# A change to a kernel

A Trainium2 kernel in raw Bass for eight cores. Each change is traced through the code before it is run; then its result is given, and at the end why.

## The inputs

From the reference program:

~~~python
D_MODEL = 4096
BATCH = 1
SEQ = 8192
DEPTH = 1
PLE_DIM = 256
HEAD_DIM = 64
ATTN_WIDTH = D_MODEL // 2
N_Q_HEADS = ATTN_WIDTH // HEAD_DIM
GQA_GROUP = 8
N_KV_HEADS = N_Q_HEADS // GQA_GROUP
KV_WIDTH = N_KV_HEADS * HEAD_DIM
WINDOW = 128
BLOCK = 128
POOL_WINDOWS = (2, 4, 8, 16)
N_POOL_GROUPS = 4
POOL_WIDTH = D_MODEL // 2
POOL_GROUP_DIM = POOL_WIDTH // N_POOL_GROUPS
IN_WIDTH = ATTN_WIDTH + 2 * KV_WIDTH + POOL_WIDTH + 2 * D_MODEL
D_FF = 11008
CONV_WIDTH = 3
RMS_EPS = 1e-6
MASK_VALUE = -1e30
kernel_name = "hybrid_swa_sink_pool_convffn_ple"
def setup_inputs(seed: int = 0) -> dict:
    key = jax.random.key(seed)
    ks = jax.random.split(key, 24)
    f32 = jnp.float32
    def w(k, shape, fan_in):
        return jax.random.normal(k, shape, f32) * (fan_in ** -0.5)
    def gain(k, n):
        return 1.0 + 0.05 * jax.random.normal(k, (DEPTH, n), f32)
    return {
        "x": jax.random.normal(ks[0], (BATCH, SEQ, D_MODEL), f32),
        "p": jax.random.normal(ks[1], (DEPTH, BATCH, SEQ, PLE_DIM), f32),
        "norm_mix_pre": gain(ks[2], D_MODEL),
        "w_in": w(ks[3], (DEPTH, D_MODEL, IN_WIDTH), D_MODEL),
        "attn_sinks": jax.random.normal(ks[4], (DEPTH, N_Q_HEADS), f32),
        "w_pool": w(ks[5], (DEPTH, N_POOL_GROUPS, POOL_GROUP_DIM, POOL_GROUP_DIM), POOL_GROUP_DIM),
        "pool_scale": 1.0 + 0.1 * jax.random.normal(ks[6], (DEPTH, POOL_WIDTH), f32),
        "w_branch_attn": w(ks[7], (DEPTH, ATTN_WIDTH, D_MODEL), ATTN_WIDTH),
        "w_branch_pool": w(ks[8], (DEPTH, POOL_WIDTH, D_MODEL), POOL_WIDTH),
        "w_out": w(ks[9], (DEPTH, D_MODEL, D_MODEL), D_MODEL),
        "norm_mix_post": gain(ks[10], D_MODEL),
        "norm_ffn_pre": gain(ks[11], D_MODEL),
        "w_up": w(ks[12], (DEPTH, D_MODEL, 2 * D_FF), D_MODEL),
        "conv_w": w(ks[13], (DEPTH, CONV_WIDTH, 2 * D_FF), CONV_WIDTH),
        "conv_b": 0.01 * jax.random.normal(ks[14], (DEPTH, 2 * D_FF), f32),
        "w_down": w(ks[15], (DEPTH, D_FF, D_MODEL), D_FF),
        "norm_ffn_post": gain(ks[16], D_MODEL),
        "norm_ple_gate": gain(ks[17], D_MODEL),
        "w_ple_gate": w(ks[18], (DEPTH, D_MODEL, D_MODEL), D_MODEL),
        "w_ple": w(ks[19], (DEPTH, PLE_DIM, D_MODEL), PLE_DIM),
        "norm_ple_post": gain(ks[20], D_MODEL),
    }
~~~

## The kernel

This version passes the check below. Parts that the changes do not touch are left out, as marked.

~~~python
import numpy as np
from contextlib import ExitStack
import concourse.bass as bass
import concourse.mybir as mybir
from concourse.bass_utils import run_bass_kernel_spmd
F32 = mybir.dt.float32
BF16 = mybir.dt.bfloat16
AF = mybir.ActivationFunctionType
ALU = mybir.AluOpType
D = 4096
NCH = 32
DFF = 11008
NFF = 86
TOK = 1024
NE = 1026
NP = 342
HALO = 134
NH = TOK + HALO
NHP = 386
EO = HALO - 2
T0 = EO - 128
NU = 1044
NUP = 348
UO = EO - 18
KW = T0 + 1280
COL_K, COL_V, COL_U, COL_GA, COL_GP = 2048, 2304, 2560, 4608, 8704
EPS = 1e-6
N_CORES = 8
POOL_WINDOWS = (2, 4, 8, 16)
N_BF = 14
RING0 = 184320
ARENA = RING0 + 2048 * N_BF
NRES = 76
NDIR = 33
XP = 256
XROW = XP + TOK
NSTREAM = NFF - NRES
def kf(ks, f):
    return [(k, f) for k in ks]
K32 = list(range(32))
K16 = list(range(16))
def up_order():
    return list(range(NRES, NFF)) + list(range(NDIR)) + list(range(NDIR, NRES))
# ... lines 44 to 60 left out
P1 = [30, 31] + list(range(22, 30)) + list(range(22))
P2 = list(range(28, 32)) + list(range(28))
# ... lines 63 to 78 left out
    dn = [[(k, 2 * g + j) for k in down_order(g) for j in (0, 1)] for g in range(16)]
# ... lines 80 to 85 left out
BLOCKS = {"wdnh": 4, "wpl0": 6, "wpl": 2}
def nblocks(name):
    return BLOCKS.get(name, 8)
def slab_table():
    seq, at, pos = [], {}, {}
    def seg(key, name, n):
        at.setdefault(key, len(seq))
        p0 = pos.get(name, 0)
        pos[name] = p0 + n
        seq.extend((name, p0 + i) for i in range(n))
# ... lines 96 to 115 left out
    for f in range(2, 32):
        seg(("o", f), "wout", 4)
    for j in range(NFF):
        seg(("up", j), "wup", 8)
    for g in range(14):
        seg(("dn", g), "wdn", 21)
        seg(("dnh", g), "wdnh", 1)
    at[("dn", 14)] = at[("dn", 15)] = len(seq)
    for i in range(21):
        seq.extend([("wdn", 14 * 21 + i), ("wdn", 15 * 21 + i)])
    seq.extend([("wdnh", 14), ("wdnh", 15)])
    seg(("pg", 0), "wg", 12)
    seg(("pl", 0), "wpl0", 1)
    for f in range(3, 32):
        seg(("pg", f), "wg", 4)
        seg(("pl", f), "wpl", 1)
    at["end"] = len(seq)
    return seq, at
def GATE_ORDER(f):
    return ("ga", "ya", "gp", "yp") if f > 0 else ("ga", "gp", "yp", "ya")
def bank_table():
    out, n, alt = {}, [0, 0], [0]
    def put(key, p=None):
        if p is None:
            p = alt[0]
            alt[0] ^= 1
        n[p] += 1
        out[key] = (p, n[p])
    def pool(gi):
        for j in range(4):
            put(("pw", 4 * gi + j))
# ... lines 147 to 170 left out
SLABS, AT = slab_table()
GRP = bank_table()
def end_of(key):
    n = {"k": 4, "u": 4, "pw": 2, "q": 4, "ga": 4, "gp": 4, "ya": 2, "yp": 2, "pg": 4, "pl": 1, "dn": 22, "up": 8,
         "o": 4}[key[0]]
    if key in (("o", 0), ("o", 1)):
        return AT[("o", 0)] + 8
    if key == ("pg", 0):
        return AT[key] + 12
    if key[0] == "dn" and key[1] >= 14:
        return AT[key] + 44
    return AT[key] + n
def third_unit(f, t):
    if f < 2:
        return None
    at_ = {2: 0, 4: 1, 7: 2, 10: 3, 12: 4, 15: 5, 18: 6, 20: 7, 23: 8}
    u = at_.get(12 * (f % 2) + t)
    return None if u is None else 9 * (f // 2 - 1) + u
UNITS = 72
def unit(n):
    u = n % 9
    return n // 9, u // 2, (u % 2 if u < 8 else None)
def down_slab(g, pos):
    if g >= 14:
        return AT[("dn", g)] + 2 * (pos // 4) + g - 14
    return AT[("dn", g)] + pos // 4
# ... lines 197 to 214 left out
    def dies(s):
        return down_slab(15, max(order.index(2 * s), order.index(2 * s + 1))) + 1
# ... lines 217 to 233 left out
def h2_homes():
    r = {i: s for w, i, s, f in pass2_loads() if w == "r"}
    return [43, 44] + [r[2 * m] for m in range(2, 16)]
def last_tenants():
    return {s: (w, i) for w, i, s, f in pass2_loads() if s not in h2_homes()}
def urgent():
    return {f[1] for w, i, s, f in pass2_loads() if f[0] == "st"}
def pass3_slots():
    t = last_tenants()
    order = sorted(t, key=lambda s: (t[s][0] == "x", t[s][1]))
    return order[:8], order[8:]
def after_pass():
    t = last_tenants()
    return [t[s][1] for s in pass3_slots()[0] if t[s][0] == "x"]
def pass3_order():
    t = last_tenants()
    stay = {P2[t[s][1]]: s for s in pass3_slots()[1]}
    have_r = list(range(24, 32))
    first = [c for c in have_r if c in stay]
    second = [c for c in stay if c not in have_r]
    third = [c for c in have_r if c not in stay]
    return first + second + third + [c for c in range(24) if c not in stay], stay
# ... lines 256 to 278 left out
    def put(key, b):
        b = b if b < 38 else b - 5
        if b >= 40:
            n.setdefault(b, (nstream + 45 - b) // 6 if b < 46 else 1)
        n[b] = n.get(b, 0) + 1
        out[key] = (b, 16 * n[b])
# ... lines 285 to 302 left out
LAND = landings()
V_BANK = (6, 7, 0, 1, 2)
def build_nc():
    nc = bass.Bass("TRN2", target_bir_lowering=False, dynamic_dma_scratch_size=4096)
    P = plans()
    uo = up_order()
    do = [down_order(g) for g in range(16)]
    def din(name, shape, dt=F32):
        return nc.dram_tensor(name, list(shape), dt, kind="ExternalInput").ap()
    def dscr(name, shape, dt=F32):
        return nc.dram_tensor(name, list(shape), dt, kind="Internal").ap()
# ... lines 314 to 326 left out
    out_d = nc.dram_tensor("out", [NCH, 128, TOK], F32, kind="ExternalOutput").ap()
# ... lines 328 to 335 left out
    with st:
        def sb(name, shape, dt):
            return st.enter_context(nc.sbuf_tensor("sb_" + name, list(shape), dt))
        def sem(name):
            return st.enter_context(nc.semaphore("s_" + name))
        def sems(name, n):
            return [sem(f"{name}{i}") for i in range(n)]
        arena = sb("arena", [128, ARENA // 2], BF16)
        gains = sb("gains", [128, 6, NCH], F32)
# ... lines 345 to 356 left out
        ps = st.enter_context(nc.psum_tensor("ps", [128, 8, 512], F32))
        def av(off, n, dt):
            nb = n * (4 if dt == F32 else 2)
            assert off % 4 == 0 and nb % 4 == 0 and off + nb <= ARENA, (off, nb)
            v = arena[:, off // 2:(off + nb) // 2]
            return v.bitcast(F32) if dt == F32 else v
        def avs(off, count, n, dt):
            nb = n * (4 if dt == F32 else 2)
            return [av(off + i * nb, n, dt) for i in range(count)]
        wbf = avs(RING0, N_BF, 1024, BF16)
        SZ_H0 = NCH * NH * 2
        SZ_E = NE * 2
        SL = NE * 4
        h0 = avs(0, NCH, NH, BF16)
        O_AT = SZ_H0
        at = avs(O_AT, 16, NE, BF16)
        O_PO = O_AT + 16 * SZ_E
        po = avs(O_PO, 16, NE, BF16)
        O_T = O_PO + 16 * SZ_E
        kd = avs(O_T, 4, KW, BF16)
        O_V = O_T + 4 * KW * 2
        vt = avs(O_V, 10, 576, BF16)
        vtall = av(O_V, 5760, BF16)
        O_E = O_V + 10 * 1152
# ... lines 381 to 384 left out
        O_SG = O_E + 6208 + 8192
        SGA = [av(O_T, NE, F32), av(O_V, NE, F32)]
        SGP = [av(O_SG, NE, F32), av(O_V + 4104, NE, F32)]
        MST = avs(O_E, 2, NE, BF16)
# ... lines 389 to 400 left out
        O_S = NCH * SZ_E
# ... lines 402 to 405 left out
        sq1 = avs(O_S + 27 * SL, 2, TOK, BF16)
        h1p = avs(0, NCH, NE, BF16)
# ... lines 408 to 410 left out
        O_AH = NRES * 2048
# ... lines 412 to 421 left out
        h2p = [av(4096 * h2_homes()[i // 2] + 2048 * (i % 2), TOK, BF16) for i in range(NCH)]
        sq2 = avs(41 * 4096, 2, TOK, BF16)
        SG = [slot[38], slot[39]]
# ... lines 425 to 427 left out
        pTt = avs(40 * 4096, 2, TOK, BF16)
# ... lines 429 to 431 left out
        X1 = {i: slot1[s] for part in L1 for w, i, s, f in part if w == "x"}
        RR1 = {i: rs1[P1[i] % 8] for i in range(2, 10)}
        RR1.update({i: (late1[s - 28] if s >= 28 else slot1[s]) for part in L1 for w, i, s, f in part if w == "r"})
        X2 = {i: slot[s] for w, i, s, f in L2 if w == "x"}
# ... lines 436 to 443 left out
        s_p = sems("p_in", 2)
# ... lines 445 to 458 left out
        s_pe = sem("slab_used")
# ... lines 460 to 467 left out
        s_sqrt = sem("sqrt_act")
# ... lines 469 to 478 left out
        s_h = sem("h_act")
        s_gelu = sem("gelu_act")
        s_const = sem("const_dve")
        s_h0 = sem("h0_dve")
        s_rstd = sem("rstd_dve")
        s_kd = sem("kd_dve")
        s_hacc = sem("head_acc_dve")
        s_rstdT = sem("rstd_tokens_dve")
        s_mx = sem("mx_dve")
        s_msk = sem("mask_dve")
        s_at = sem("at_dve")
        s_qf = sem("third_read")
        s_mgd = sem("merged_dve")
        s_x = sem("x_dve")
        s_lx = sem("x1_dve")
        s_conv_done = sem("conv_dve")
        s_prod = sem("prod_dve")
        s_r3 = sem("r3_dve")
        s_chain = sem("chain_dve")
        s_acc = sem("acc_dve")
        s_free = sems("set_read", 2)
        s_pair = sems("pair_read", 4)
        def s3(ap):
            return ap.rearrange("p (h n) -> p h n", h=3)
        def s2(ap):
            return ap.rearrange("p (h n) -> p h n", h=2)
        def set_done(e, key):
            p, n = GRP[key]
            e.wait_ge(s_free[p], n)
        def bank3(key):
            return 3 * GRP[key][0]
        def psum3(key, w=NP):
            return ps[:, bank3(key):bank3(key) + 3, 0:w]
        PAIR, npair = {}, [0, 0, 0, 0]
        def put_pair(key, q):
            npair[q] += 1
            PAIR[key] = (q, npair[q])
# ... lines 516 to 526 left out
        def psum2(key):
            q = PAIR[key][0]
            return ps[:, 2 * q:2 * q + 2, :]
        def pair_done(e, key):
            q, n = PAIR[key]
            e.wait_ge(s_pair[q], n)
        stream = [(g, k) for g in range(15) for k in do[g] if k >= NRES]
        def landed(e, key):
            b, n = LAND[key]
            e.wait_ge(s_in[b], n)
# ... lines 537 to 539 left out
        XST = {key: (n % 10, 16 * (n // 10 + 1)) for n, key in enumerate(xorder)}
        LST = {c: (c % 4, 16 * (c // 4 + 1 + (c % 4 < 2))) for c in range(30)}
        R3ST = {f: (f % 8, 16 * (f // 8 + 1 + (4 if f % 8 < 6 else 3))) for f in range(24)}
        def x_stored(e, p, i):
            b, n = XST[(p, i)]
            e.wait_ge(s_xst[b], n)
# ... lines 546 to 548 left out
        def stored_a(e, i):
            q, n = a_stored[i]
            e.wait_ge(s_ao[q], n)
        def up_index(i):
            return uo.index(i)
        def tensor(t):
            def slab(s):
                t.wait_ge(s_w[s % N_BF], 16 * (s // N_BF + 1))
                return wbf[s % N_BF]
            def take(key):
                p, n = GRP[key]
                if n > 1:
                    t.wait_ge(s_free[p], n - 1)
                return 3 * p
            def take_pair(key):
                q, n = PAIR[key]
                if n > 1:
                    t.wait_ge(s_pair[q], n - 1)
                return 2 * q
            def chunk(s0, ns, b0, npc, pw, rhs, before=None):
                for i in range(ns):
                    w = slab(s0 + i)
                    nb = nblocks(SLABS[s0 + i][0])
                    for q in range(nb):
                        k = 8 * i + q
                        if before is not None:
                            before(k)
                        for h in range(npc):
                            mm = t.matmul(out=ps[:, b0 + h, 0:pw], lhsT=w[:, q * 128:(q + 1) * 128], rhs=rhs(k, h),
                                          start=(k == 0), stop=(k == 8 * ns - 9 + nb))
                    mm.then_inc(s_pe, 1)
                    yield i
            def run(steps):
                for _ in steps:
                    pass
# ... lines 584 to 595 left out
                def kq(kt, h, dst, q0, w):
                    return t.matmul(out=dst, lhsT=kd[j][64 * h:64 * h + 64, T0 + 128 * kt:T0 + 128 * kt + 128],
                                    rhs=atall[64 * h:64 * h + 64, 2 * p:2 * p + 2, q0:q0 + w], start=True, stop=True)
# ... lines 599 to 614 left out
                def v1(kt, h):
                    o = 128 * j + (0 if h else 64)
                    return vt[kt][:, o:o + 128]
# ... lines 618 to 635 left out
            def attention(n):
                if n is None:
                    return
                if n >= 2:
                    values(n - 2)
                if n < UNITS and unit(n)[2] != 1:
                    scores(n)
# ... lines 643 to 710 left out
            for f in range(16):
                if f == 0:
                    t.wait_ge(s_sqrt, 1)
                if f == 1:
                    t.wait_ge(s_kd, 4)
# ... lines 716 to 720 left out
            def rhs_e(k, h):
                return h0[k][:, EO + h * NP:EO + (h + 1) * NP]
# ... lines 723 to 776 left out
                          skip_group_check=True)
            mm.then_inc(s_penorm, 1)
            bu = [bank3(("up", 0, 0)), bank3(("up", 0, 1))]
            take(("up", 0, 0))
            take(("up", 0, 1))
            t.wait_ge(s_sqrt, 2)
            for i in range(8):
                w = slab(AT[("up", 0)] + i)
                for q in range(8):
                    n, j = 4 * i + q // 2, q % 2
                    if j == 0:
                        t.wait_ge(s_halo, 1 if n < 16 else 3)
                        t.wait_ge(s_h, 2 * n + 1)
                    if n == 0:
                        t.wait_ge(s_x, j + 1)
                    for h in range(3):
                        mm = t.matmul(out=ps[:, bu[j] + h, 0:NP], lhsT=w[:, q * 128:(q + 1) * 128],
                                      rhs=h1p[n][:, h * NP:(h + 1) * NP], start=(n == 0), stop=(n == 31))
                    if q == 7:
                        mm.then_inc(s_pe, 1)
                    if j == 1:
                        t.wait_ge(s_h, 2 * n + 2)
                        for h in range(2):
                            mm = t.matmul(out=ps[:, 6 + h, :], lhsT=ones_b[:], rhs=sq1[n % 2][:, h * 512:(h + 1) * 512],
                                          start=(n == 0), stop=(n == 31))
# ... lines 802 to 858 left out
            pair_done(t, ("d", 28))
            for h in range(2):
                mm = t.matmul(out=ps[:, h, :], lhsT=ones_f[:], rhs=acce[:, h * 512:(h + 1) * 512], start=True, stop=True)
            mm.then_inc(s_penorm, 1)
            t.wait_ge(s_sqrt, 4)
            for f in range(3):
                take_pair(("g", f))
            for i in range(12):
                w = slab(AT[("pg", 0)] + i)
                for q in range(8):
                    n, f = (8 * i + q) // 3, (8 * i + q) % 3
                    if f == 0:
                        t.wait_ge(s_h, 64 + 2 * n + 1)
                    if n == 0 and f > 0:
                        t.wait_ge(s_x, 33 + f)
                    for h in range(2):
                        mm = t.matmul(out=ps[:, 2 * f + h, :], lhsT=w[:, q * 128:(q + 1) * 128],
                                      rhs=h2p[n][:, h * 512:(h + 1) * 512], start=(n == 0), stop=(n == 31))
                    if q == 7:
                        mm.then_inc(s_pe, 1)
                    if f == 2:
                        if n == 0:
                            t.wait_ge(s_x, 36)
                        t.wait_ge(s_h, 64 + 2 * n + 2)
                        for h in range(2):
                            mm = t.matmul(out=ps[:, 6 + h, :], lhsT=ones_b[:], rhs=sq2[n % 2][:, h * 512:(h + 1) * 512],
                                          start=(n == 0), stop=(n == 31))
                        mm.then_inc(s_pesq, 1)
            t.wait_ge(s_sqrt, 5)
            for q in range(2):
                t.wait_ge(s_p[q], 16)
            w = slab(AT[("pl", 0)])
            for f in range(3):
                b0 = take_pair(("p", f))
                for k in range(2):
                    q = 2 * f + k
                    for h in range(2):
                        mm = t.matmul(out=ps[:, b0 + h, :], lhsT=w[:, q * 128:(q + 1) * 128],
                                      rhs=pTt[k][:, h * 512:(h + 1) * 512], start=(k == 0), stop=(k == 1))
                mm.then_inc(s_pe if f == 2 else s_pepl, 1)
            for f in range(3, 32):
                b0 = take_pair(("g", f))
                run(chunk(AT[("pg", f)], 4, b0, 2, 512, lambda k, h: h2p[k][:, h * 512:(h + 1) * 512]))
                b0 = take_pair(("p", f))
                run(chunk(AT[("pl", f)], 1, b0, 2, 512, lambda k, h: pTt[k][:, h * 512:(h + 1) * 512]))
            t.wait_ge(s_acc, 93)
            pair_done(t, ("p", 31))
            pair_done(t, ("g", 31))
            pair_done(t, ("p", 30))
            pair_done(t, ("g", 30))
            for h in range(2):
                mm = t.matmul(out=ps[:, h, :], lhsT=ones_f[:], rhs=accf[:, h * 512:(h + 1) * 512], start=True, stop=True)
            mm.then_inc(s_penorm, 1)
        def scalar(a):
            def sqrt(dst, src):
                return a.activation(out=dst, in_=src, func=AF.Sqrt, bias=epst[:])
            for c in range(NCH):
                landed(a, ("xh", c))
                if c >= 3:
                    a.wait_ge(s_hacc, c - 2)
                a.activation(out=sqh[c % 2] if c else acch, in_=xh[c % 9], func=AF.Square).then_inc(s_sq, 1)
            a.wait_ge(s_pe, 4)
            a.activation(out=s3(kraw), in_=ps[:, 3:6, 0:NHP], func=AF.Copy).then_inc(s_raw, 1)
            a.wait_ge(s_pev, 1)
            for n in (2, 3, 4, 0, 1):
# ... lines 924 to 929 left out
            a.wait_ge(s_hsum, 1)
            sqrt(s3(rstd_b[:, 0:NH]), ps[:, 0:3, 0:NHP]).then_inc(s_sqrt, 1)
            a.wait_ge(s_hsum, 2)
            sqrt(rstdT[:, 0:9], ps[:, 6, 0:9])
            a.activation(out=rstdT[0:2, 9:10], in_=ps[0:2, 6, 9:10], func=AF.Sqrt, bias=epst[0:2, :]).then_inc(s_sqrtT, 1)
            a.wait_ge(s_sink, 16)
            a.activation(out=esink[:], in_=esink[:], func=AF.Exp).then_inc(s_esink, 1)
            a.wait_ge(s_rstdT, 1)
            a.wait_ge(s_raw, 6)
            for i in range(10):
# ... lines 940 to 942 left out
                a.activation(out=vt[i][0:m, 0:512].rearrange("p (j n) -> p j n", j=4)[:, :, 64:128],
                             in_=vraw[i // 2][0:m, 256 * (i % 2):256 * (i % 2) + 256].rearrange("p (j n) -> p j n", j=4),
                             func=AF.Copy, scale=rstdT[0:m, i:i + 1]).then_inc(s_v, 1)
            def pool_maps(gi, js=range(4)):
                for j in js:
                    f = 4 * gi + j
                    if j % 2 == 0:
                        a.wait_ge(s_pepw, 2 * gi + j // 2 + 1)
                    else:
                        a.wait_ge(s_pe, (AT[("pw", 3, j // 2)] if gi == 3 else AT[("pw", gi)] + j // 2) + 1)
                    if f == 0:
                        a.wait_ge(s_small, 32)
                    p = GRP[("pw", f)][0]
                    a.activation(out=s3(po[f]), in_=psum3(("pw", f)), func=AF.Copy,
                                 scale=pscale[:, f:f + 1]).then_inc(s_free[p], 1)
            for f in range(16):
                if f % 4 == 1 and f > 4:
                    pool_maps(f // 4 - 1)
            def weights(n):
                p, tt, s = unit(n)
                b0 = (3, 5)[n % 2]
                a.wait_ge(s_pes, n + 1)
                if n >= 3:
                    a.wait_ge(s_pepv, n - 2)
                if tt < 4:
                    a.activation(out=s2(Et[n % 3]), in_=ps[:, b0:b0 + 2, :], func=AF.Exp, scale=0.125).then_inc(s_exp, 1)
                else:
                    a.activation(out=s2(Ex), in_=ps[:, b0:b0 + 2, 0:8], func=AF.Exp, scale=0.125).then_inc(s_exp, 1)
            def out_of_bank(n):
                p, tt, s = unit(n)
# ... lines 973 to 987 left out
            def attention(n):
                if n is None:
                    return
                if n >= 2:
                    out_of_bank(n - 2)
                if n < UNITS:
                    weights(n)
# ... lines 995 to 1002 left out
            def gate(s, f):
# ... lines 1004 to 1009 left out
                if s[0] == "g":
# ... lines 1011 to 1014 left out
                    dst = (SGA if s == "ga" else SGP)[f % 2]
                    a.activation(out=dst, in_=dst, func=AF.Sigmoid).then_inc(s_sig, 1)
                if s == "ga" and 1 <= f <= 30:
                    a.wait_ge(s_mgd, f)
# ... lines 1019 to 1024 left out
            def halo1(f):
                i = POS1[f]
                return a.activation(out=Rh[:, 2 * i:2 * i + 2], in_=ps[:, bank3(("o", f)), 0:2], func=AF.Copy,
                                    scale=gains[:, 1, f:f + 1])
            for f in range(32):
                a.wait_ge(s_pe, end_of(("o", f)))
                src = psum3(("o", f))
                if f < 30:
                    if f >= 8:
                        a.wait_ge(s_rst[f % 8], 16 * (f // 8))
                    a.activation(out=s3(rs1[f % 8]), in_=src, func=AF.Copy).then_inc(s_rcopy, 1)
                    halo1(f)
                if f >= 2:
# ... lines 1038 to 1040 left out
                    sq.then_inc(s_free[GRP[("o", f)][0]], 1)
                    a.wait_ge(s_rcopy, f + 1)
                    a.dma_start(out=R1_d[f], in_=rs1[f % 8][:, 2:NE]).then_inc(s_rst[f % 8], 16)
                else:
                    sq.then_inc(s_lastsq, 1)
                    halo1(f).then_inc(s_rcopy, 1)
            a.wait_ge(s_penorm, 1)
            sqrt(s2(rpost[:, 2:NE]), ps[:, 6:8, :])
            sqrt(rpost[:, 0:2], ps[:, bank3(("o", 30)), 400:402]).then_inc(s_sqrt, 1)
            for i in range(NCH):
                c = P1[i]
                a.wait_ge(s_x, i + 1)
                a.activation(out=h1p[i][:, 2:NE], in_=X1[i][:, 2:NE], func=AF.Copy,
                             scale=gains[:, 2, c:c + 1]).then_inc(s_h, 1)
                if i >= 2:
                    a.wait_ge(s_pesq, i - 1)
                a.activation(out=sq1[i % 2], in_=X1[i][:, 2:NE], func=AF.Square).then_inc(s_h, 1)
                if i < 2:
                    a.dma_start(out=x1_d[c], in_=X1[i][:, 2:NE]).then_inc(s_lst[i], 16)
            a.wait_ge(s_pesq, 32)
            sqrt(s2(rstd_b[:, 2:NE]), ps[:, 6:8, :])
            sqrt(rstd_b[:, 0:2], ps[:, bank3(("up", 0, 0)), 400:402]).then_inc(s_sqrt, 1)
            nst = [0]
            def store_a(j):
                i = uo[j]
                if not NDIR <= i < NRES:
                    a.wait_ge(s_prod, j + 1)
                    q = nst[0] % 2
                    nst[0] += 1
                    a.dma_start(out=a_d[i], in_=aout[q]).then_inc(s_ao[q], 16)
            def store_x1(c):
                a.wait_ge(s_lx, c + 1)
                a.dma_start(out=x1_d[c], in_=slot1[c % 4][:, 2:NE]).then_inc(s_lst[c % 4], 16)
            def gelu(j):
                a.wait_ge(s_conv_done, 2 * j + 1)
                if j >= 2:
                    a.wait_ge(s_prod, j - 1)
                a.activation(out=gact[j % 2], in_=cv[0], func=AF.Gelu_apprx_tanh).then_inc(s_gelu, 1)
            for j in range(NFF):
                gelu(j)
# ... lines 1081 to 1086 left out
                a.wait_ge(s_ao[q], 16 * ((NFF - NRES + NDIR + 1 - q) // 2))
            for f in range(28):
                a.wait_ge(s_pe, end_of(("dn", f // 2)))
                src = psum2(("d", f))
                if f >= 2:
                    a.wait_ge(s_rst2[f % 2], 16 * (f // 2))
                a.activation(out=s2(r2s[f % 2]), in_=src, func=AF.Copy).then_inc(s_rcopy, 1)
                if f >= 2:
                    a.wait_ge(s_acc, 31 + f - 1)
                a.activation(out=s2(sqe if f else acce), in_=src, func=AF.Square).then_inc(s_pair[PAIR[("d", f)][0]], 1)
                a.wait_ge(s_rcopy, 32 + f + 1)
                a.dma_start(out=R2_d[f], in_=r2s[f % 2]).then_inc(s_rst2[f % 2], 16)
            a.wait_ge(s_pe, end_of(("dn", 14)))
            a.wait_ge(s_acc, 31 + 27)
            for f in range(28, 32):
                a.activation(out=s2(sqlast[f - 28]), in_=psum2(("d", f)), func=AF.Square).then_inc(s_lastsq, 1)
            for q in range(2):
                a.wait_ge(s_rst2[q], 16 * 14)
            a.activation(out=s2(r2s[0]), in_=psum2(("d", 28)), func=AF.Copy).then_inc(s_pair[PAIR[("d", 28)][0]], 1)
            a.wait_ge(s_penorm, 2)
            sqrt(s2(rstd_b[:, 0:TOK]), ps[:, 0:2, :]).then_inc(s_sqrt, 1)
            def store_x(p, i, dst, src):
                b, n = XST[(p, i)]
                if n > 16:
                    a.wait_ge(s_xst[b], n - 16)
                a.dma_start(out=dst, in_=src).then_inc(s_xst[b], 16)
            for i in range(NCH):
                c = P2[i]
                a.wait_ge(s_x, 32 + i + 1)
                a.activation(out=h2p[i], in_=X2[i], func=AF.Copy, scale=gains[:, 4, c:c + 1]).then_inc(s_h, 1)
                if i >= 2:
                    a.wait_ge(s_pesq, 32 + i - 1)
                a.activation(out=sq2[i % 2], in_=X2[i], func=AF.Square).then_inc(s_h, 1)
                if i in urgent():
                    store_x(2, i, x2_d[c], X2[i])
            a.wait_ge(s_pesq, 64)
            sqrt(s2(rstd_b[:, 0:TOK]), ps[:, 6:8, :]).then_inc(s_sqrt, 1)
            for i in after_pass():
                store_x(2, i, x2_d[P2[i]], X2[i])
            def sigmoid(f):
                pair_done(a, ("g", f))
                a.activation(out=SG[f % 2], in_=SG[f % 2], func=AF.Sigmoid).then_inc(s_sig, 1)
            def square3(f):
                pair_done(a, ("p", f))
                if f >= 2:
                    a.wait_ge(s_acc, 62 + f - 1)
                a.activation(out=sqf if f else accf, in_=r3s[f % 8], func=AF.Square).then_inc(s_rsq, 1)
                if f < 24:
                    a.dma_start(out=R3_d[f], in_=r3s[f % 8]).then_inc(s_rst[f % 8], 16)
# ... lines 1136 to 1142 left out
            a.wait_ge(s_penorm, 3)
            sqrt(s2(rstd_b[:, 0:TOK]), ps[:, 0:2, :]).then_inc(s_sqrt, 1)
            for i in range(NCH):
                a.wait_ge(s_x, 64 + i + 1)
                store_x(3, i, out_d[P3[i]], X3[i])
            for b in range(10):
                a.wait_ge(s_xst[b], max(n for (bb, n) in XST.values() if bb == b))
        def vector(v):
            nchain = [0]
            def link(ins):
                nchain[0] += 1
                ins.then_inc(s_chain, 1)
                v.wait_ge(s_chain, nchain[0])
            def accumulate(acc, sq, n):
                v.tensor_tensor(out=acc, in0=acc, in1=sq, op=ALU.add).then_inc(s_acc, 1)
                v.wait_ge(s_acc, n)
            def recip(w):
                return v.reciprocal(out=rstd_b[:, 0:w], in_=rstd_b[:, 0:w])
# ... lines 1161 to 1164 left out
            for c in range(NCH):
                landed(v, ("xh", c))
                v.tensor_scalar(out=h0[c], in0=xh[c % 9], scalar1=gains[:, 0, c:c + 1], scalar2=None,
                                op0=ALU.mult).then_inc(s_h0, 1)
                if c:
                    v.wait_ge(s_sq, c + 1)
                    v.tensor_tensor(out=acch, in0=acch, in1=sqh[c % 2], op=ALU.add).then_inc(s_hacc, 1)
                    v.wait_ge(s_hacc, c)
            v.wait_ge(s_sqrt, 1)
            recip(NH).then_inc(s_rstd, 1)
            v.wait_ge(s_sqrtT, 1)
# ... lines 1176 to 1178 left out
            def kd_half(j, src):
                p0 = 64 * (j % 2)
                v.memset(ap=kd[j][:, NH:KW], constant=0.0)
                v.tensor_tensor(out=s3(kd[j][p0:p0 + 64, 0:NH]), in0=src[p0:p0 + 64], in1=s3(rstd_b[p0:p0 + 64, 0:NH]),
                                op=ALU.mult).then_inc(s_kd, 1)
            v.wait_ge(s_raw, 1)
            kd_half(0, s3(kraw))
# ... lines 1186 to 1190 left out
            for f in range(16):
                gi = f // 4
                v.wait_ge(s_pe, end_of(("u", f)))
                v.tensor_tensor(out=s3(ut), in0=psum3(("u", f), NUP), in1=s3(rstd_b[:, UO:UO + NU]),
                                op=ALU.mult).then_inc(s_free[GRP[("u", f)][0]], 1)
                set_done(v, ("u", f))
                cur, width, i = ut, 1, 0
# ... lines 1198 to 1213 left out
            def masked(n):
                p, tt, s = unit(n)
                v.wait_ge(s_exp, n + 1)
                if tt < 4:
                    e, mk = Et[n % 3], mask[:, 1 if tt == 0 else 0, :]
                else:
                    e, mk = Ex, maskt[:]
                v.tensor_tensor(out=e, in0=e, in1=mk, op=ALU.mult).then_inc(s_msk, 1)
            def divided(n):
                p, tt, s = unit(n)
                if s == 0:
                    return
                g, w = 5 * p + tt, (256 if tt < 4 else 2)
                r, x = rt[g % 2][:, 0:2 * w], nt[g % 2][:, 0:2 * w]
                v.wait_ge(s_den, n + 1)
                link(v.reciprocal(out=r, in_=r))
                v.tensor_tensor(out=atall[:, 2 * p:2 * p + 2, 256 * tt:256 * tt + w], in0=s2(x), in1=s2(r),
                                op=ALU.mult).then_inc(s_at, 1)
            def attention(n):
                if n is None:
                    return
                if n >= 2:
                    divided(n - 2)
                if n < UNITS:
                    masked(n)
            def third(f, h, last, dst):
                if h < 2:
                    v.wait_ge(s_third, 2 * f + h + 1)
                else:
                    v.wait_ge(s_pe, last)
                v.tensor_tensor(out=dst[:, h * NP:(h + 1) * NP], in0=ps[:, (3 * f + h) % 2, 0:NP],
                                in1=rstd_b[:, EO + h * NP:EO + (h + 1) * NP], op=ALU.mult).then_inc(s_qf, 1)
            v.wait_ge(s_mask, 48)
            for f in range(16):
# ... lines 1248 to 1253 left out
            def gate(s, f):
# ... lines 1255 to 1266 left out
                if (s, f) == ("yp", 0):
                    attention(UNITS)
                    attention(UNITS + 1)
                v.wait_ge(s_pe, end_of((s, f)))
                p = GRP[(s, f)][0]
                if s[0] == "g":
                    v.tensor_tensor(out=s3(dst), in0=psum3((s, f)), in1=s3(rstd_b[:, EO:EO + NE]),
                                    op=ALU.mult).then_inc(s_free[p], 1)
                    return
                v.wait_ge(s_sig, sig_n[("ga" if s == "ya" else "gp", f)])
                v.tensor_tensor(out=s3(dst), in0=s3(dst), in1=psum3((s, f)), op=ALU.mult).then_inc(s_free[p], 1)
                if s == ("yp" if f else "ya"):
                    set_done(v, ("ya", f))
# ... lines 1280 to 1292 left out
            for f in range(1, 32):
# ... lines 1294 to 1299 left out
                accumulate(accs, sqc, f)
            v.wait_ge(s_sqrt, 2)
            v.reciprocal(out=rpost, in_=rpost).then_inc(s_rstd, 1)
            v.wait_ge(s_rstd, 2)
            def residual(c, X, R, gi, rstd):
                link(v.scalar_tensor_tensor(out=R, in0=R, scalar=gains[:, gi, c:c + 1], in1=rstd, op0=ALU.mult,
                                            op1=ALU.mult))
                return v.tensor_tensor(out=X, in0=X, in1=R, op=ALU.add)
            for i in range(NCH):
                c = P1[i]
                landed(v, ("x1", i))
                if i < 2:
                    residual(c, s3(X1[i]), psum3(("o", c)), 1, s3(rpost)).then_inc(s_x, 1)
                    continue
                if i >= 10:
                    landed(v, ("r1", i))
                else:
                    v.wait_ge(s_rst[c % 8], 16 * (c // 8 + 1))
                residual(c, X1[i][:, 2:NE], RR1[i][:, 2:NE], 1, rpost[:, 2:NE]).then_inc(s_x, 1)
            v.wait_ge(s_sqrt, 3)
            recip(NE).then_inc(s_rstd, 1)
            v.wait_ge(s_rstd, 3)
            def conv(j, val):
                i = uo[j]
                f = NFF + i if val else i
                u, d = ug[val], cv[val]
                v.wait_ge(s_pe, end_of(("up", j)) - (0 if val or j == 0 else 4))
                p = GRP[("up", j, val)][0]
                if j >= 1:
                    v.wait_ge(s_conv_done, 2 * j - 1 + val)
                v.tensor_tensor(out=s3(u), in0=psum3(("up", j, val)), in1=s3(rstd_b[:, 0:NE]),
                                op=ALU.mult).then_inc(s_free[p], 1)
                set_done(v, ("up", j, val))
                if not val and j >= 1:
# ... lines 1334 to 1340 left out
                if val:
# ... lines 1342 to 1345 left out
                    else:
# ... lines 1347 to 1349 left out
                        dst = aout[n % 2]
                    v.tensor_tensor(out=dst, in0=d, in1=gact[j % 2], op=ALU.mult).then_inc(s_prod, 1)
                    v.wait_ge(s_prod, j + 1)
            out_no = {i: n for n, i in enumerate(x for x in uo if not NDIR <= x < NRES)}
            def again(c):
                landed(v, ("lx", c))
                landed(v, ("lr", c))
                residual(c, slot1[c % 4][:, 2:NE], slot1[4 + c % 4][:, 2:NE], 1, rpost[:, 2:NE]).then_inc(s_lx, 1)
# ... lines 1358 to 1366 left out
            for f in range(1, 32):
# ... lines 1368 to 1373 left out
                accumulate(acce, sqe if f < 28 else sqlast[f - 28], 31 + f)
            v.wait_ge(s_sqrt, 4)
            recip(TOK).then_inc(s_rstd, 1)
            v.wait_ge(s_rstd, 4)
            for i in range(NCH):
                c = P2[i]
                landed(v, ("x2", i))
                if 1 <= i < 4:
                    residual(c, s2(X2[i]), psum2(("d", c)), 3, s2(rstd_b[:, 0:TOK])).then_inc(s_x, 1)
                    continue
                if i >= 4:
                    landed(v, ("r2", i))
                residual(c, X2[i], RR2[i], 3, rstd_b[:, 0:TOK]).then_inc(s_x, 1)
            v.wait_ge(s_sqrt, 5)
            recip(TOK).then_inc(s_rstd, 1)
            v.wait_ge(s_rstd, 5)
            def ple_gate(f):
                v.wait_ge(s_pe, end_of(("pg", f)) if f >= 3 else AT[("pg", 0)] + 12)
                if f >= 2:
                    pair_done(v, ("p", f - 2))
                v.tensor_tensor(out=s2(SG[f % 2]), in0=psum2(("g", f)), in1=s2(rstd_b[:, 0:TOK]),
                                op=ALU.mult).then_inc(s_pair[PAIR[("g", f)][0]], 1)
            def ple_prod(f):
                if f < 2:
                    v.wait_ge(s_pepl, f + 1)
                else:
                    v.wait_ge(s_pe, AT[("pl", max(f, 3))] + 1 if f >= 3 else AT[("pl", 0)] + 1)
                v.wait_ge(s_sig, 64 + f + 1)
                if f >= 8:
# ... lines 1403 to 1408 left out
                v.tensor_tensor(out=s2(r3s[f % 8]), in0=s2(SG[f % 2]), in1=psum2(("p", f)),
                                op=ALU.mult).then_inc(s_pair[PAIR[("p", f)][0]], 1)
            def ple_square(f):
                v.wait_ge(s_rsq, f + 1)
                accumulate(accf, sqf, 62 + f)
# ... lines 1414 to 1424 left out
            ple_square(31)
            v.wait_ge(s_sqrt, 6)
            recip(TOK).then_inc(s_rstd, 1)
            v.wait_ge(s_rstd, 6)
            for i in range(NCH):
                if P3[i] not in STAY:
                    landed(v, ("x3", i))
                if P3[i] < 24:
                    landed(v, ("r3", i))
                residual(P3[i], X3[i], RR3[i], 5, rstd_b[:, 0:TOK]).then_inc(s_x, 1)
        def gpsimd(g):
            def fetch(s):
                name, idx = SLABS[s]
                if s >= N_BF:
                    g.wait_ge(s_pe, s - N_BF + 1)
                g.dma_start(out=wbf[s % N_BF][:, 0:128 * nblocks(name)], in_=wd[name][idx]).then_inc(s_w[s % N_BF], 16)
# ... lines 1441 to 1453 left out
            def link(ins):
                nh[0] += 1
                ins.then_inc(s_hchain, 1)
                g.wait_ge(s_hchain, nh[0])
# ... lines 1458 to 1466 left out
            g.tensor_tensor(out=h1all[:, 0:16, 0:2], in0=xc2[:, 0:16, :],
                            in1=gpos[:, 0:16].unsqueeze(2).broadcast_to([128, 16, 2]), op=ALU.mult).then_inc(s_halo, 1)
            link(g.tensor_tensor(out=Rh[:], in0=xc, in1=xc, op=ALU.mult))
            for n in (32, 16, 8, 4):
                link(g.tensor_tensor(out=Rh[:, 0:n], in0=Rh[:, 0:n], in1=Rh[:, n:2 * n], op=ALU.add))
            g.tensor_tensor(out=Rh[:, 0:2], in0=Rh[:, 0:2], in1=Rh[:, 2:4], op=ALU.add).then_inc(s_halo, 1)
            g.wait_ge(s_halo, 2)
            g.wait_ge(s_x, 18)
            g.tensor_tensor(out=h1all[:, 16:32, 0:2], in0=xc2[:, 16:32, :],
                            in1=gpos[:, 16:32].unsqueeze(2).broadcast_to([128, 16, 2]), op=ALU.mult).then_inc(s_halo, 1)
            for s in range(AT[("up", 0)] + N_BF, AT[("pg", 0)] + 4):
                fetch(s)
            g.wait_ge(s_pe, AT[("pg", 0)])
            g.wait_ge(s_acc, 62)
            for q in range(2):
                g.dma_start(out=pTt[q], in_=pT_in[q]).then_inc(s_p[q], 16)
            for s in range(AT[("pg", 0)] + 4, len(SLABS)):
                fetch(s)
        def sync(y):
            def load_x(c):
                if c >= 9:
                    y.wait_ge(s_sq, c - 8)
                    y.wait_ge(s_h0, c - 8)
                y.dma_start(out=xh[c % 9], in_=xT[c][:, XP - HALO:XROW]).then_inc(s_in[LAND[("xh", c)][0]], 16)
# ... lines 1491 to 1501 left out
            def dup(j):
                p0 = 64 * (j % 2)
                y.wait_ge(s_kd, j + 1)
                y.dma_start(out=kd[j][64 - p0:128 - p0, 0:NH], in_=kd[j][p0:p0 + 64, 0:NH]).then_inc(s_kdup[j], 16)
# ... lines 1506 to 1514 left out
            def put(key, dst, src):
                y.dma_start(out=dst, in_=src).then_inc(s_in[LAND[key][0]], 16)
# ... lines 1517 to 1545 left out
            def streamed(n):
                g, k = stream[n]
                return down_slab(15 if g == 14 else g, do[g].index(k)) + 1
            def load_stream():
                n = ringpos[0]
                if n >= len(stream):
                    return
                g, k = stream[n]
                ringpos[0] += 1
                if g == 0:
                    stored_a(y, k)
                if n >= 6:
                    y.wait_ge(s_pe, streamed(n - 6))
                y.dma_start(out=ring[n % 6], in_=a_d[k]).then_inc(s_ring[n % 6], 16)
# ... lines 1560 to 1609 left out
        s_pepl = sem("ple_summed")
# ... lines 1611 to 1617 left out
def _pack(w, seq, nb=8):
    kk, n = w.shape
    wb = w.reshape(kk // 128, 128, n // 128, 128)
    ks = np.array([k for k, _ in seq])
    fs = np.array([f for _, f in seq])
    out = np.empty((len(seq) // nb, 128, nb, 128), np.float32)
    for s in range(len(seq) // nb):
        out[s] = wb[ks[s * nb:s * nb + nb], :, fs[s * nb:s * nb + nb], :].transpose(1, 0, 2)
    return out.reshape(len(seq) // nb, 128, nb * 128)
# ... lines 1627 to 1639 left out
def make_in_maps(inp, cores=range(N_CORES)):
    f = lambda a: np.ascontiguousarray(np.asarray(a, dtype=np.float32))
    P = plans()
# ... lines 1643 to 1646 left out
    gains = np.ascontiguousarray(gl.reshape(6, NCH, 128).transpose(2, 0, 1)).reshape(128, 6 * NCH)
# ... lines 1648 to 1665 left out
        wpl0=_pack(f(inp["w_ple"])[0], P["wpl0"], 6), wpl=_pack(f(inp["w_ple"])[0], P["wpl"], 2),
        gains=gains, convp=convp, pscale=pscale, sinks=sinks, mask=mask, maskt=mt)
# ... lines 1668 to 1684 left out
_NC_CACHE = {}
def kernel(**inputs):
    if "nc" not in _NC_CACHE:
        _NC_CACHE["nc"] = build_nc()
    nc = _NC_CACHE["nc"]
    in_maps = make_in_maps(inputs)
    res = run_bass_kernel_spmd(nc, in_maps, core_ids=list(range(N_CORES)))
    out = np.concatenate([np.asarray(r["out"], dtype=np.float32).reshape(D, TOK).T for r in res.results], axis=0)
    return np.ascontiguousarray(out).reshape(1, N_CORES * TOK, D)
~~~

## The check

Each version is built for the chip and then run in the instruction-level simulator with its race detector on. The run must end, and the outputs must be finite and agree with the reference within bounds. A version can fail by a data race, a semaphore race, a deadlock, NaN or inf, wrong values, a read of memory that it has not written, or a refusal by the build. The simulator fills memory that was never written with NaN and refuses most reads of bytes that still belong to an earlier tile.

## Change 1, to the kernel above

~~~diff
--- before.py
+++ after.py
@@ -125,9 +125,10 @@
         seq.extend([("wdn", 14 * 21 + i), ("wdn", 15 * 21 + i)])
     seq.extend([("wdnh", 14), ("wdnh", 15)])
     seg(("pg", 0), "wg", 12)
-    seg(("pl", 0), "wpl0", 1)
     for f in range(3, 32):
         seg(("pg", f), "wg", 4)
+        if f == 3:
+            seg(("pl", 0), "wpl0", 1)
         seg(("pl", f), "wpl", 1)
     at["end"] = len(seq)
     return seq, at
@@ -786,7 +787,7 @@
                     n, j = 4 * i + q // 2, q % 2
                     if j == 0:
                         t.wait_ge(s_halo, 1 if n < 16 else 3)
-                        t.wait_ge(s_h, 2 * n + 1)
+                        t.wait_ge(s_h, 2 * n + 1 + (n == 31))
                     if n == 0:
                         t.wait_ge(s_x, j + 1)
                     for h in range(3):
@@ -868,7 +869,7 @@
                 for q in range(8):
                     n, f = (8 * i + q) // 3, (8 * i + q) % 3
                     if f == 0:
-                        t.wait_ge(s_h, 64 + 2 * n + 1)
+                        t.wait_ge(s_h, 64 + 2 * n + 1 + (n == 31))
                     if n == 0 and f > 0:
                         t.wait_ge(s_x, 33 + f)
                     for h in range(2):
@@ -884,21 +885,22 @@
                             mm = t.matmul(out=ps[:, 6 + h, :], lhsT=ones_b[:], rhs=sq2[n % 2][:, h * 512:(h + 1) * 512],
                                           start=(n == 0), stop=(n == 31))
                         mm.then_inc(s_pesq, 1)
-            t.wait_ge(s_sqrt, 5)
-            for q in range(2):
-                t.wait_ge(s_p[q], 16)
-            w = slab(AT[("pl", 0)])
-            for f in range(3):
-                b0 = take_pair(("p", f))
-                for k in range(2):
-                    q = 2 * f + k
-                    for h in range(2):
-                        mm = t.matmul(out=ps[:, b0 + h, :], lhsT=w[:, q * 128:(q + 1) * 128],
-                                      rhs=pTt[k][:, h * 512:(h + 1) * 512], start=(k == 0), stop=(k == 1))
-                mm.then_inc(s_pe if f == 2 else s_pepl, 1)
             for f in range(3, 32):
                 b0 = take_pair(("g", f))
                 run(chunk(AT[("pg", f)], 4, b0, 2, 512, lambda k, h: h2p[k][:, h * 512:(h + 1) * 512]))
+                if f == 3:
+                    t.wait_ge(s_sqrt, 5)
+                    for q in range(2):
+                        t.wait_ge(s_p[q], 16)
+                    w = slab(AT[("pl", 0)])
+                    for e in range(3):
+                        b0 = take_pair(("p", e))
+                        for k in range(2):
+                            q = 2 * e + k
+                            for h in range(2):
+                                mm = t.matmul(out=ps[:, b0 + h, :], lhsT=w[:, q * 128:(q + 1) * 128],
+                                              rhs=pTt[k][:, h * 512:(h + 1) * 512], start=(k == 0), stop=(k == 1))
+                        mm.then_inc(s_pe if e == 2 else s_pepl, 1)
                 b0 = take_pair(("p", f))
                 run(chunk(AT[("pl", f)], 1, b0, 2, 512, lambda k, h: pTt[k][:, h * 512:(h + 1) * 512]))
             t.wait_ge(s_acc, 93)
@@ -1050,8 +1052,9 @@
             for i in range(NCH):
                 c = P1[i]
                 a.wait_ge(s_x, i + 1)
-                a.activation(out=h1p[i][:, 2:NE], in_=X1[i][:, 2:NE], func=AF.Copy,
-                             scale=gains[:, 2, c:c + 1]).then_inc(s_h, 1)
+                if i < 31:
+                    a.activation(out=h1p[i][:, 2:NE], in_=X1[i][:, 2:NE], func=AF.Copy,
+                                 scale=gains[:, 2, c:c + 1]).then_inc(s_h, 1)
                 if i >= 2:
                     a.wait_ge(s_pesq, i - 1)
                 a.activation(out=sq1[i % 2], in_=X1[i][:, 2:NE], func=AF.Square).then_inc(s_h, 1)
@@ -1096,9 +1099,10 @@
                 a.activation(out=s2(sqe if f else acce), in_=src, func=AF.Square).then_inc(s_pair[PAIR[("d", f)][0]], 1)
                 a.wait_ge(s_rcopy, 32 + f + 1)
                 a.dma_start(out=R2_d[f], in_=r2s[f % 2]).then_inc(s_rst2[f % 2], 16)
-            a.wait_ge(s_pe, end_of(("dn", 14)))
             a.wait_ge(s_acc, 31 + 27)
             for f in range(28, 32):
+                if f % 2 == 0:
+                    a.wait_ge(s_pe, end_of(("dn", 14)) - (f == 28))
                 a.activation(out=s2(sqlast[f - 28]), in_=psum2(("d", f)), func=AF.Square).then_inc(s_lastsq, 1)
             for q in range(2):
                 a.wait_ge(s_rst2[q], 16 * 14)
@@ -1113,7 +1117,8 @@
             for i in range(NCH):
                 c = P2[i]
                 a.wait_ge(s_x, 32 + i + 1)
-                a.activation(out=h2p[i], in_=X2[i], func=AF.Copy, scale=gains[:, 4, c:c + 1]).then_inc(s_h, 1)
+                if i < 31:
+                    a.activation(out=h2p[i], in_=X2[i], func=AF.Copy, scale=gains[:, 4, c:c + 1]).then_inc(s_h, 1)
                 if i >= 2:
                     a.wait_ge(s_pesq, 32 + i - 1)
                 a.activation(out=sq2[i % 2], in_=X2[i], func=AF.Square).then_inc(s_h, 1)
@@ -1316,6 +1321,9 @@
                 else:
                     v.wait_ge(s_rst[c % 8], 16 * (c // 8 + 1))
                 residual(c, X1[i][:, 2:NE], RR1[i][:, 2:NE], 1, rpost[:, 2:NE]).then_inc(s_x, 1)
+            v.wait_ge(s_x, 32)
+            v.tensor_scalar(out=h1p[31][:, 2:NE], in0=X1[31][:, 2:NE], scalar1=gains[:, 2, P1[31]:P1[31] + 1], scalar2=None,
+                            op0=ALU.mult).then_inc(s_h, 1)
             v.wait_ge(s_sqrt, 3)
             recip(NE).then_inc(s_rstd, 1)
             v.wait_ge(s_rstd, 3)
@@ -1384,6 +1392,9 @@
                 if i >= 4:
                     landed(v, ("r2", i))
                 residual(c, X2[i], RR2[i], 3, rstd_b[:, 0:TOK]).then_inc(s_x, 1)
+            v.wait_ge(s_x, 64)
+            v.tensor_scalar(out=h2p[31], in0=X2[31], scalar1=gains[:, 4, P2[31]:P2[31] + 1], scalar2=None,
+                            op0=ALU.mult).then_inc(s_h, 1)
             v.wait_ge(s_sqrt, 5)
             recip(TOK).then_inc(s_rstd, 1)
             v.wait_ge(s_rstd, 5)
~~~

### Trace

1. The hunks in the diff's order.
 - `slab_table`: the one `wpl0` slab moves from before `("pg", 3)` to after it, so the ring `wbf`, `s_w` and `s_pe` indices shift.
 - Tensor, `up` loop: the `s_h` wait for n = 31, j = 0 goes from 63 to 64.
 - Tensor, `pg` loop: the `s_h` wait for n = 31 goes from 127 to 128.
 - Tensor, end pass: the p0..p2 matmuls, with the `s_sqrt` and `s_p` waits, move behind the matmuls of `("g", 3)`.
 - Scalar, pass 1: the `h1p[31]` activation and its `s_h` increment go away.
 - Scalar, down tail: the `s_pe` wait splits into end-1 for f = 28 and end for f = 30.
 - Scalar, pass 2: the `h2p[31]` activation goes away.
 - Vector, passes 1 and 2: a `tensor_scalar` writes `h1p[31]`, then `h2p[31]`, each with an `s_h` increment.

2. Slab order. The table now reads pg0 (12 slabs), pg3 (4), pl0 (1), pl3 (1), pg4 and so on. With A = AT[("pg", 0)], pg3 sits at A+12..A+15, pl0 at A+16 and pl3 at A+17. PE consumes pg3 through `chunk` (four increments), then pl0 (one increment, at e = 2), then pl3. That is the same order, so slot `s % N_BF` and the `s_pe` counts agree. `nblocks` goes by name: 6 for `wpl0`, and q = 2e+k ends at 5. `end_of(("pg", 3))` is A+16, which is right for four slabs of pg3. The printed part of `ple_prod` waits for AT[("pl", 0)]+1 at f = 2, hence A+17, which is the increment at e = 2. The counts close.

3. The loop variable. Inside the moved block the loop uses `e`, so the outer `f` stays 3 for the later `take_pair(("p", f))`. `b0` is set again before the pl3 chunk. The chunk generator of g3 has run out by then, so no late binding bites.

4. Down tail. The tail of the slab list is 42 `wdn` slabs of groups 14 and 15 alternating, then `wdnh` 14 and `wdnh` 15, so the end is AT+44. At count 43 the half slab of group 14 is done, and f = 28 and 29 are group 14. For f = 30 and 31 the wait is 44. Squares of 28 and 29 read pairs of group 14 while PE may still write group 15. Whether `PAIR` separates those is in lines 516 to 526, left out, but four live tiles of two banks each fill the eight banks without sharing, as `psum2` addresses `2*q:2*q+2`. No fault follows from the printed lines.

5. Operands of the new Vector instructions. `X1[31]` is float32 in SBUF, the scalar is a `[128, 1]` float32 column of `gains`, and the output is bf16 in SBUF. There is a `v.wait_ge(s_x, 32)` in front, so the residual's write of `X1[31]` is complete before it is read. The ALU and the per-partition scalar form match the existing `h0[c]` instruction. Both are legal. ACT also reads `X1[31]` for the square, which is a read beside a read.

6. Who increments `s_h` in pass 1? ACT gives, for i = 0..30, one increment for `h1p[i]` and one for `sq1[i % 2]`, so 62 in all, and at i = 31 only the square. Vector gives one for `h1p[31]`. The total is 64, so the wait of 64 at n = 31 needs both and is sound in itself. The later base of 64 for pass 2 also holds.

7. Do the waits below 64 still mean what they meant? Tensor at n = 30 waits `s_h >= 2*30+2 = 62` before it reads `sq1[0]`. Before the change only ACT incremented, in queue order with each increment on completion, so 62 meant that square 30 was done. Now 62 can also be ACT at 61 (`h1p[30]` done) plus Vector's one. The question is whether anything holds Vector's increment back until ACT's square 30 is complete.

8. What Vector waits for: `landed(v, ("x1", 31))`, `landed(v, ("r1", 31))`, then `s_x >= 32`, which its own residuals give. None of the printed waits concerns `s_h` or `s_pesq`. The loads behind `landed` are in `pass1_loads` and `sync`, partly left out. They may wait for an old slot tenant to be released, but the tenant of the slot taken by chunk 31 is an earlier chunk, and a load for 31 that required square 30 would have to wait on the chunk that comes just before it. ACT at i = 30 is meanwhile held by `a.wait_ge(s_pesq, 29)`, that is by PE's sum of n = 28. So ACT can sit at 61 or less while Vector has finished residual 31 and the `tensor_scalar`.

9. Worked values. ACT finishes `h1p[30]`: 61 from ACT. Square 30 waits or is still running. Vector finishes the `tensor_scalar` on chunk 31: `s_h` is 62. Tensor at n = 30, j = 1 passes `t.wait_ge(s_h, 62)` and reads `sq1[0]`, in which the square of n = 28 still stands or square 30 is half written. Nothing printed orders Vector's increment against this wait. If ACT lags further, the same happens earlier: at n = 29 the wait of 59 or 60 can likewise be met with one ACT increment missing, and then `h1p[29]` itself can be read too soon. As the Bass engines run separate streams ordered only through semaphores, as the Trainium skill's architecture page says, this is a real ambiguity.

10. Pass 2 repeats it. ACT gives 62 for i < 31, then one square; Vector adds one after `s_x >= 64`. At n = 30 the wait of 64+62 = 126 can be the base of 64, ACT's 61 and Vector's one. `sq2[0]` and the sum in banks 6 and 7 suffer in the same way. A wait on `s_h` in the left-out `sync` code may share the ambiguity, if it is for less than the full count and nothing orders Vector's increment after it.

11. The moved p0..p2, for a possible cycle. `ple_gate(2)` waits `pair_done(v, ("p", 0))`, and p0 now comes on PE after g3. PE's `take_pair(("g", 3))` waits for the earlier tenant of g3's pair. If that tenant is g2 or one of p0..p2, PE waits for a read that needs p0, and the kernel would stop. If it is g0 or g1, Vector frees it after `s_sqrt` 5 and its reciprocal, and PE proceeds. Banks 0..5 hold g0..g2, so q = 0, 1, 2 belong to them. The place of g3 is in the left-out lines, so this stays open. It is met only after pass 1.

12. Weighing. The shared count of `s_h` between ACT and Vector is met first, in pass 1. It is a wait that different increments can meet: 62 from ACT alone, or 61 plus Vector's. The underlying unordered accesses to `sq1` are a data race, but they arise from that semaphore. The possible stop at g3 lies later and rests on unseen lines. The forecast is a semaphore race on `s_h`.

Verdict before the run: it fails with a semaphore race (chance of passing: 6 in 100).

### Result

The version failed with a semaphore race.

~~~text
SemaphoreRace: DVE (I-48011) increments semaphore 226:s_h_act from 62 to 63 and is not ordered after PE (I-18116)'s wait for it >= 39, which can be met by Activation (I-45355) (incremented it to 39) and also by this update: on hardware the wait may pass after either.
~~~

## Trying a fix

Steps 7 to 9 found it: DVE's 62-to-63 increment belongs to `h1p[31]`, and PE's wait for 39 to `h1p[19]`; step 10 gives the pass 2 twin. Vector must wait until ACT's 62 increments of each pass have landed: 62, then 126.

~~~diff
--- before.py
+++ after.py
@@ -1323,4 +1323,5 @@
                 residual(c, X1[i][:, 2:NE], RR1[i][:, 2:NE], 1, rpost[:, 2:NE]).then_inc(s_x, 1)
             v.wait_ge(s_x, 32)
+            v.wait_ge(s_h, 62)
             v.tensor_scalar(out=h1p[31][:, 2:NE], in0=X1[31][:, 2:NE], scalar1=gains[:, 2, P1[31]:P1[31] + 1], scalar2=None,
                             op0=ALU.mult).then_inc(s_h, 1)
@@ -1394,4 +1395,5 @@
                 residual(c, X2[i], RR2[i], 3, rstd_b[:, 0:TOK]).then_inc(s_x, 1)
             v.wait_ge(s_x, 64)
+            v.wait_ge(s_h, 126)
             v.tensor_scalar(out=h2p[31], in0=X2[31], scalar1=gains[:, 4, P2[31]:P2[31] + 1], scalar2=None,
                             op0=ALU.mult).then_inc(s_h, 1)
~~~

Waits up to 62 and 126 then count ACT's increments alone, and 64 and 128 need both engines. ACT reaches 62 and 126 from residuals already issued and PE sums that do not need chunk 31, so no cycle arises there. Totals stay. The open risks are a left-out wait for exactly 63 or 127, the pair that `("g", 3)` takes, and what `sqlast` overlays at the earlier `s_pe` count. Chance of passing: 62 in 100.

The patched version passed the check.

The run confirms that the two waits clear the report; they were tested only together, and not on a chip. The patch cures the fault but orders more than needed: the copies of chunk 31 now wait for square 30 and, through `a.wait_ge(s_pesq, i - 1)`, for PE's sum of n = 28. A semaphore of Vector's own would spare that. "Waits up to 62 and 126 then count ACT's increments alone" is false from 64 on: pass 1's Vector increment is in the base.

## Why change 1 failed

For a wait for at least a count, an increment that it did not count is safe when it is ordered after the wait, or after the increments that the wait counted; Vector's was ordered after neither. The rule comes from how such a wait is met, and the message applies it. Before the change ACT alone raised `s_h`, in queue order, so each threshold 2n+1 and 2n+2 identified one write.

A chip could be harmed. The Trainium skill's architecture page says engines run in parallel, ordered only by semaphores, so a Vector increment that came ahead of ACT's 39th, which no printed line excludes, would let PE read `h1p[19]` before it is written (not run).

The trace in hindsight. Steps 7 to 9 decided it, and they hold. The trace worked the case at 62 and at n = 29; the message names an earlier threshold with the same cause. Step 8 partly guessed at the slot loads in left-out lines; the message settles that they do not order Vector after that wait. Step 10's pass 2 twin was not reported, yet the patched version repairs it too, so no run tested it alone. Step 11's possible stop at `("g", 3)` and step 4's pairs rested on left-out lines; the patched version leaves both pieces of code alone and passes the check, so neither stops it there.

To carry over. When one write of a counted series moves to another engine, check whether its increment still goes to the shared semaphore: every earlier threshold can then be met by the new engine's count unless something orders that increment after those waits, or after the increments that they count.
